# A change to a kernel

A Trainium2 kernel in raw Bass. Each change is traced through the code before it is run; then its result is given, and at the end why.

## The inputs

From the reference program:

~~~python
D_MODEL = 1024
BATCH = 1
SEQ = 256
DEPTH = 2
ROPE_THETA = 10000.0
EPS = 1e-6
LN_EPS = 1e-5
MLA_H = 8
MLA_NOPE = 64
MLA_ROPE = 32
MLA_V = 64
Q_LORA = 256
KV_LORA = 128
ATTN_BLOCK = 128
GDN_H = 4
GDN_DK = 128
GDN_DV = 128
CONV_W = 4
GDN_CHUNK = 64
ML_H = 4
ML_DK = 64
ML_DV = 128
ML_CHUNK = 64
SWA_H = 8
SWA_KV = 2
SWA_D = 64
WINDOW = 128
N_EXPERTS = 64
N_GROUPS = 8
TOPK_GROUPS = 4
TOP_K = 8
D_EXPERT = 256
D_SHARED = 256
ROUTED_SCALE = 2.5
DISPATCH_BLOCK = 128
DN_ALPHA = (2 * DEPTH) ** 0.25
DN_BETA = (8 * DEPTH) ** -0.25
EV_SIZES = (Q_LORA, KV_LORA + MLA_ROPE, GDN_H * GDN_DK, GDN_H * GDN_DK, GDN_H * GDN_DV, GDN_H, GDN_H, GDN_H * GDN_DV)
OD_SIZES = (ML_H * ML_DK, ML_H * ML_DK, ML_H * ML_DV, ML_H, ML_H, ML_H * ML_DV, SWA_H * SWA_D, SWA_KV * SWA_D, SWA_KV * SWA_D)
EV_IN = sum(EV_SIZES)
OD_IN = sum(OD_SIZES)
EV_MIX = MLA_H * MLA_V + GDN_H * GDN_DV
OD_MIX = ML_H * ML_DV + SWA_H * SWA_D
kernel_name = "hybrid_mla_gdn_mlstm_swa_moe_deepnorm"
~~~

The reference program's inputs, by name, type and shape:

~~~text
x: float32 [1, 256, 1024]
positions: int32 [1, 256]
ev_w_in: float32 [1, 1024, 2472]
mla_q_norm: float32 [1, 256]
mla_w_qb: float32 [1, 256, 768]
mla_kv_norm: float32 [1, 128]
mla_w_kvb: float32 [1, 128, 1024]
gdn_conv: float32 [1, 4, 1536]
gdn_a_log: float32 [1, 4]
gdn_dt_bias: float32 [1, 4]
gdn_norm: float32 [1, 128]
ev_w_out: float32 [1, 1024, 1024]
od_w_in: float32 [1, 1024, 2312]
mlstm_b_i: float32 [1, 4]
mlstm_b_f: float32 [1, 4]
mlstm_norm: float32 [1, 512]
swa_sinks: float32 [1, 8]
od_w_out: float32 [1, 1024, 1024]
ln1_g: float32 [2, 1024]
ln1_b: float32 [2, 1024]
router_w: float32 [2, 1024, 64]
router_b: float32 [2, 64]
moe_w_gate: float32 [2, 64, 1024, 256]
moe_w_up: float32 [2, 64, 1024, 256]
moe_w_down: float32 [2, 64, 256, 1024]
shared_w_gate: float32 [2, 1024, 256]
shared_w_up: float32 [2, 1024, 256]
shared_w_down: float32 [2, 256, 1024]
ln2_g: float32 [2, 1024]
ln2_b: float32 [2, 1024]
~~~

## The kernel

This version passes the check below. Parts that the changes do not touch are left out, as marked.

~~~python
from contextlib import ExitStack
import numpy as np
import concourse.bass as bass
from concourse import mybir
F32 = mybir.dt.float32
BF16 = mybir.dt.bfloat16
F32R = mybir.dt.float32r
I32 = mybir.dt.int32
ALU = mybir.AluOpType
ACT = mybir.ActivationFunctionType
AX = mybir.AxisListType
P = 128
D = 1024
S = 256
NT = S // P
KD = D // P
HALF = KD // 2
BANK = 512
N_EXP = 64
# ... lines 20 to 23 left out
FE = 256
KF = FE // P
CAPACITY = 32
# ... lines 27 to 30 left out
MAX_OVER = 64
# ... lines 32 to 36 left out
QUADS = N_EXP // 8
# ... lines 38 to 51 left out
QUARTER = P // 4
CONV_W = 4
LH, LK, LV = 4, 64, 128
# ... lines 55 to 65 left out
def semaphore_groups(made, prefixes):
    return [named(**{n[len(p) + 1:]: sem for n, sem in made.items() if n.startswith(p + "_")}) for p in prefixes]
# ... lines 68 to 73 left out
def zeroed(nc, made):
    numbers = sorted(sem.num for sem in made.values())
    first = numbers[0]
    for i, n in enumerate(numbers):
        if i + 1 == len(numbers) or numbers[i + 1] != n + 1:
            nc.gpsimd.sem_clear(range(first, n + 1))
            first = numbers[i + 1] if i + 1 < len(numbers) else 0
class Chain:
    def __init__(self, eng, sem):
        self.eng, self.sem, self.n = eng, sem, 0
    def __call__(self, instruction):
        self.n += 1
        instruction.then_inc(self.sem, 1)
        self.eng.wait_ge(self.sem, self.n)
def over(ap, axis, n):
    v = ap.unsqueeze(axis)
    shape = list(v.shape)
    shape[axis] = n
    return v.to_broadcast(shape)
def persistent(ctx, nc):
# ... lines 94 to 106 stand in the diff
    k.upto = sb("upto", [P, P])
    k.no_later = sb("no_later", [P, 2 * P])
    k.no_later_T = sb("no_later_T", [P, P])
    k.off_strict = sb("off_strict", [P, P])
    k.block8 = sb("block8", [P, P])
# ... lines 112 to 166 left out
def gain_centred(nc, k, w, t, centre, op):
    return nc.vector.scalar_tensor_tensor(w.resid[:, t, :], w.resid[:, t, :], centre, k.ln[:, 0, :], op, ALU.mult)
def scale_shifted(nc, k, w, t):
    return nc.vector.scalar_tensor_tensor(k.x[:, t, :], w.resid[:, t, :], w.rstd[:, t:t + 1], k.ln[:, 1, :], ALU.mult, ALU.add)
# ... lines 171 to 174 left out
EXPERT_SEMAPHORES = dict(
    experts="router gu0a gu0b gu1a gu1b dn0 dn1 dn_first dn_norm dn_tokens",
    moe="mixed variance1 root1 normed1 tables shared_w shared_wd xT_psum xT dve x_high parts logits scores selected places "
            "table_sb table_dram "
            "table_back shared_up shared_h shared_silu shared_hT_psum shared_hT "
            "match early_match early_gather early_xsel match_bf quad_gates slot_gates gates_read silu h up up_half gather_a gather_b xsel_a xsel_b turned turned_sb "
            "gates matchT half_combined match_turned high low down combined "
            "y_ready sums0 squared0 variance root resid1 centred1 act_ln normed stored eps")
def load_up_half(sp, k, d, layer, par, pair, half, sem):
    sp.dma_start(k.w_up[2 * par + half][:].rearrange("p a k f -> p (a k f)").unsqueeze(1),
                 d.moe_up[layer, bass.ds(pair, 1), :, half].rearrange("i p e n -> p i (e n)")).then_inc(sem, 16)
def load_up_single(sp, k, d, layer, place, pair, which, half, sem):
    own = slice(place * KD * FE, (place + 1) * KD * FE)
    sp.dma_start(k.w_up[2 + half][:].rearrange("p a k f -> p (a k f)")[:, own].unsqueeze(1).unsqueeze(1),
                 d.moe_up[layer, bass.ds(pair, 1), :, half, bass.ds(which, 1)].rearrange("i p e n -> p i e n")).then_inc(sem, 16)
def load_down_half(sp, place, d, layer, double, half, sem):
    sp.dma_start(place.rearrange("p e j n -> p (e j n)").unsqueeze(1),
                 d.moe_down[layer, bass.ds(double, 1), half].rearrange("i p e n -> p i (e n)")).then_inc(sem, 16)
def load_down_part(sp, place, d, layer, double, half, part, sem):
    sp.dma_start(place.rearrange("p e j n -> p (e j n)").unsqueeze(1),
                 d.moe_down[layer, bass.ds(double, 1), half, :, 2 * part:2 * part + 2].rearrange("i p e n -> p i (e n)")
                 ).then_inc(sem, 16)
def load_down_single(sp, place, d, layer, double, half, which, sem):
    sp.dma_start(place[:, :, half * BANK:(half + 1) * BANK],
                 d.moe_down[layer, bass.ds(double, 1), half, :, bass.ds(which, 1)].rearrange("i p e (j n) -> p (i e j) n", j=KF)
                 ).then_inc(sem, 16)
def down_ring(k, half):
    return k.w_down_both[:, 2 * half:2 * half + 2].rearrange("p e j n -> p (e j n)").rearrange("p (e j n) -> p e j n", e=4, j=KF)
def load_early_experts(sp, k, d, layer, x, places_0_1_free):
    sp.dma_start(k.router_w[:], d.router_w[layer].rearrange("(k p) e -> p k e", k=KD)).then_inc(x.router, 16)
    sp.dma_start(k.router_b[:], d.router_b[layer:layer + 1].to_broadcast([P, N_EXP])).then_inc(x.router, 16)
# ... lines 206 to 208 left out
    load_down_half(sp, down_ring(k, 0), d, layer, 1, 0, x.dn0)
def output_and_experts(nc, k, d, layer, x, s, border, chunks, mixer, out=None, fetch_next=None):
# ... lines 211 to 213 left out
    def sb(name, shape, dt=F32):
        nonlocal end
        place, size = end, int(np.prod(shape[1:])) * (2 if dt is BF16 else 4)
        end += -(-size // 32) * 32
        assert end <= SHARED_OFFSET
        return at(name, shape, dt, place)
    w1 = named(**layer_norm_tiles(lambda n, sh: sb(f"mix_{n}", sh), at("mix_resid", [P, NT, D], F32, RESID_OFFSET)))
    w = named(**layer_norm_tiles(sb, at("resid", [P, NT, D], F32, RESID_OFFSET)))
# ... lines 222 to 227 left out
    shared_w = mixer.shared_w if layer else at("shared_weights", [P, 2, KD, FE], F32, SHARED_OFFSET - 8 * KF * D)
    high = at("out_high", [P, D], F32R, SHARED_OFFSET)
    low = at("out_low", [P, D], F32R, SHARED_OFFSET + 4 * D)
    shared_wd = k.mixT[:].rearrange("p (j c) t -> p j (c t)", j=KF)
# ... lines 232 to 234 left out
    hT = at("hT", [P, 2, KF * P], F32, end)
# ... lines 236 to 249 left out
    place = sb("place", [P, NT, N_EXP])
    sh = sb("shared_h", [P, NT, FE])
    ssilu = sb("shared_silu", [P, NT, FE])
    shT = sb("shared_hT", [P, NT, KF, P])
    count = sb("expert_tokens", [MAX_OVER, NT, N_EXP])
# ... lines 255 to 259 left out
    table = sb("table", [MAX_OVER, 4])
    table_i = sb("table_i", [MAX_OVER, 4], I32)
    matchT = sb("matchT", [P, 4, P], F32R)
    assert end <= SHARED_OFFSET - 8 * KF * D
    back_i = at("back_i", [P, MAX_OVER, 4], I32, SHARED_OFFSET + 15 * D)
# ... lines 265 to 272 stand in the diff
    shared_bank = (1, 7)
    def looped(q):
        return not isinstance(q, int)
    def up_bank(i):
        return 6 - i % 2
# ... lines 278 to 286 left out
        half = k.w_up[2 * par + kk // HALF][:].rearrange("p a k f -> p (a k f)")
        return half.rearrange("p (e a k f) -> p e a k f", e=2, a=2, k=HALF)[:, e, :, kk % HALF, :]
    def pe_up(half, par, i, bank, landed, by_tiles=False):
        nc.tensor.wait_ge(gu[par][half], landed)
        for kk in range(half * HALF, (half + 1) * HALF):
            if by_tiles and kk % 2 == 0:
                nc.tensor.wait_ge((s.xsel_a, s.xsel_b)[kk // 2 % 2], 2 * (kk // 4) + 2)
            for e in range(2):
                own = (2 * i + e) * SLOTS
                last = nc.tensor.matmul(k.psum[e * SLOTS:(e + 1) * SLOTS, bank, :], xsel[:, kk, own:own + SLOTS],
                                        up_view(par, e, kk), start=kk == 0, stop=kk == KD - 1)
        return last
    def pe_gather(taken, matched, chunks):
        pe_wait = nc.tensor.wait_ge
        pe_wait(s.match, matched)
        for kk in chunks:
            if kk >= 3:
                pe_wait((s.xsel_a, s.xsel_b)[(kk - 3) % 2], taken + (kk - 3) // 2 + 1)
            for t in range(NT):
                cols = slice(t * 8 * CAPACITY, (t + 1) * 8 * CAPACITY)
                for part in (x_high, x_low):
                    last = nc.tensor.matmul(k.psum[:, gather_bank[kk], cols], part[:, t, kk, :],
                                            match[:, t].rearrange("p e s -> p (e s)"), start=part is x_high, stop=part is x_low)
# ... lines 310 to 314 left out
    def pe_first_gather(t, j):
        for c in range(2):
            cols = slice(c * 8 * CAPACITY, (c + 1) * 8 * CAPACITY)
            for part in (x_high, x_low):
                last = nc.tensor.matmul(k.psum[:, first_bank[j], cols], part[:, t, 2 * j + c, :],
                                        match[:, t].rearrange("p e s -> p (e s)"), start=part is x_high, stop=part is x_low)
        return last
    def pe_gather_two(bank):
        for c in range(4):
            for t in range(NT):
                cols = slice(c * P + t * 2 * CAPACITY, c * P + (t + 1) * 2 * CAPACITY)
                for part in (x_high, x_low):
                    last = nc.tensor.matmul(k.psum[:, bank, cols], part[:, t, 4 * (bank - 4) + c, :],
                                            match[:, t, 0:2, :].rearrange("p e s -> p (e s)"), start=part is x_high,
                                            stop=part is x_low)
        return last
    def two_filled(first):
        return [xsel[:, first:first + 4, 0:P].rearrange("p c (e t s) -> p c t e s", e=2, t=NT)[:, :, t] for t in range(NT)]
# ... lines 333 to 342 left out
    def pe_turn(bank):
        for j in range(KF):
            last = nc.tensor.transpose(k.psum[:, bank, j * P:(j + 1) * P], h[:, j * P:(j + 1) * P], k.ident[:])
        return last
    def pe_turn_match(bank):
        for double in range(2):
            for t in range(NT):
                n = 2 * double + t
                last = nc.tensor.matmul(k.psum[:, bank, n * P:(n + 1) * P],
                                        match_bf[:, t, 4 * double:4 * double + 4].rearrange("p e s -> p (e s)"),
                                        k.ident_bf[:], start=True, stop=True)
        return last
    def pe_unit(places, n):
        for j in range(KF):
            for e in range(4):
                own = j * P + e % 2 * SLOTS + n % 2 * CAPACITY
                last = nc.tensor.matmul(k.psum[e * CAPACITY:(e + 1) * CAPACITY, unit_bank[n], :],
                                        hT[:, e // 2, own:own + CAPACITY], places[e][:, j, :], start=j == 0, stop=j == KF - 1)
        return last
    def pe_combine(double, half, t, begin=False):
        for o in (high, low):
            last = nc.tensor.matmul(k.psum[:, 2 * t + half, :], matchT[:, 2 * double + t, :], o[:, t * BANK:(t + 1) * BANK],
                                    start=begin and o is high, stop=True, skip_group_check=True)
# ... lines 366 to 372 left out
    def pe_pass_down(places, half, bank):
        for j in range(KF):
            for e in range(2):
                last = nc.tensor.matmul(k.psum[e * SLOTS:(e + 1) * SLOTS, bank, :], hT[:, 0, j * P + e * SLOTS:j * P + (e + 1) * SLOTS],
                                        places[e][:, j, half * BANK:(half + 1) * BANK],
                                        start=j == 0, stop=j == KF - 1)
        return last
    def pe_pass_combine(step):
        for o in (high, low):
            for t in range(NT):
                for half in range(2):
                    e = half if step == 0 else 1 - half
                    rows = slice((e * NT + t) * CAPACITY, (e * NT + t + 1) * CAPACITY)
                    last = nc.tensor.matmul(k.psum[:, 2 * t + half, :], matchT[rows, 0, :], o[rows, half * BANK:(half + 1) * BANK],
# ... lines 387 to 390 left out
    dn = [x.dn0, x.dn1]
    def sync(sp):
        mixer.sync(sp)
        mixer.over(sp)
        if layer == 0:
            sp.dma_start(shared_w[:].rearrange("p a k f -> p (a k f)"), d.shared_up[layer]).then_inc(s.shared_w, 16)
        load_down_half(sp, first_down[:], d, layer, 0, 0, x.dn_first)
# ... lines 398 to 401 left out
        sp.wait_ge(s.normed1, NT)
        load_down_part(sp, norm_down, d, layer, 1, 1, 0, x.dn_norm)
        sp.wait_ge(s.xT_psum, 2 * NT)
        sp.wait_ge(s.parts, NT)
        load_down_part(sp, token_down, d, layer, 1, 1, 1, x.dn_tokens)
# ... lines 407 to 445 stand in the diff
            sp.wait_ge(s.combined, UNITS)
            with sp.Fori(0, (n_over + 1) // 2) as i:
                experts = [sp.value_load(k.over_dram[bass.ds(2 * i + j, 1), 0:1], min_val=0,
                                         max_val=N_EXP - 1) for j in range(2)]
                sp.wait_ge(s.combined, i + UNITS + 1)
                for j, e in enumerate(experts):
# ... lines 452 to 455 left out
        if fetch_next is not None:
            fetch_next(sp)
        if out is not None:
# ... lines 459 to 463 left out
    def tensor(pe):
# ... lines 465 to 467 left out
        for t in range(NT):
            mixer.mixed_tile(pe, t)
            for half in range(2):
                output_product(nc, k, t, half, chunks, begin=False).then_inc(s.mixed, 1)
# ... lines 472 to 485 left out
        def shared_up(t, rows):
            for kk in rows:
                last = nc.tensor.matmul(k.psum[:, shared_bank[t], :], k.xT[:, kk, t * P:(t + 1) * P], shared_w[:, :, kk, :],
                                        start=kk == 0, stop=kk == KD - 1)
            return last
        def places(t):
            pe.wait_ge(s.selected, t + 1)
            nc.tensor.matmul(k.psum[:, 3 * t, N_EXP:2 * N_EXP], k.before_bf[:], sel_bf[:, t, :], start=True, stop=True
                             ).then_inc(s.places, 1)
# ... lines 495 to 498 left out
        shared_up(0, range(0, 2))
        turn_x(1)
        logits(1)
        places(0)
        shared_up(0, range(2, 4))
# ... lines 504 to 507 left out
        places(1)
        nc.tensor.matmul(k.psum[0:MAX_OVER, 0, 2 * N_EXP:(2 + NT) * N_EXP], k.ones_bf[:, 0:MAX_OVER],
                         sel_bf[:].rearrange("p t e -> p (t e)"), start=True, stop=True).then_inc(s.places, 1)
        shared_up(0, range(4, 5))
# ... lines 512 to 516 left out
        def shared_down(t, half):
            for j in range(KF):
                nc.tensor.matmul(k.psum[:, 2 * t + half, :], shT[:, t, j, :], shared_wd[:, j, half * BANK:(half + 1) * BANK],
                                 start=False, stop=True, skip_group_check=True)
        def shared_turn():
            pe.wait_ge(s.shared_h, NT)
            for t in range(NT):
                for j in range(KF):
                    last = nc.tensor.transpose(k.psum[:, 7, (t * KF + j) * P:(t * KF + j + 1) * P], sh[:, t, j * P:(j + 1) * P],
                                               k.ident[:])
# ... lines 527 to 536 stand in the diff
        def next_gathered(q):
            pe.wait_ge(s.low, 8 * q + 4)
            pe.wait_ge(s.turned_sb, 4 * q + 3)
            pe_gather(4 * (q + 1), q + 2, range(KD))
            pe.wait_ge(s.quad_gates, q + 2)
            pe.wait_ge(s.match_bf, q + 2)
            pe.wait_ge(s.xsel_b, 4 * q + 7)
            pe_slot_gates().then_inc(s.slot_gates, 1)
        def combine(q, double, n, begin=False):
# ... lines 546 to 566 stand in the diff
            pe.wait_ge(s.quad_gates, 1)
            pe.wait_ge(s.match_bf, 1)
            pe_slot_gates().then_inc(s.slot_gates, 1)
            pe_turn_match(4).then_inc(s.match_turned, 1)
            up(0, 1, 0)
            turn(0, 0)
            up(0, 1, 1)
            pe.wait_ge(s.turned_sb, 1)
            up(0, 2, 0)
# ... lines 576 to 600 stand in the diff
            up(q, 1, 1)
            pe.wait_ge(s.turned_sb, 4 * q + 1)
            up(q, 2, 0)
            turn(q, 1)
# ... lines 605 to 611 stand in the diff
                with pe.If(q == SHARED_DOWN):
                    pe.wait_ge(s.shared_wd, 16)
                    pe.wait_ge(s.shared_hT, 1)
# ... lines 615 to 621 stand in the diff
            up(q, 3, 1)
# ... lines 623 to 636 stand in the diff
        first_quad()
        with pe.Fori(1, QUADS - 1) as q:
            quad(q)
        pe.wait_ge(s.table_dram, 16)
        n_over = pe.value_load(k.over_dram[0:1, 2:3], min_val=0, max_val=MAX_OVER)
        quad(QUADS - 1, final=True)
        for n in (2, 3):
            combine(QUADS - 1, 1, n)
        with pe.If(n_over > 0):
            nc.tensor.transpose(k.psum[:, 6, 0:P], k.ident[:], k.ident[:]).then_inc(s.combined, 1)
            with pe.Fori(0, (n_over + 1) // 2) as i:
                pe.wait_ge(s.match_bf, 2 * i + QUADS + 2)
# ... lines 649 to 651 left out
                pe.wait_ge(s.xsel_a, i + 4 * QUADS + 1)
                pe.wait_ge(s.xsel_b, i + 4 * QUADS + 1)
                pe.wait_ge(gu[1][0], 128 * i + 16 * (PAIRS // 2) + 128)
                pe_up(0, 1, 0, 6, 16 * (PAIRS // 2)).then_inc(s.up_half, 1)
                pe_up(1, 1, 0, 6, 16 * (PAIRS // 2)).then_inc(s.up, 1)
# ... lines 657 to 661 left out
                pe_pass_down(k.w_down[2:4], 1, 7).then_inc(s.down, 1)
# ... lines 663 to 665 left out
                pe_pass_combine(1).then_inc(s.combined, 1)
            nc.tensor.transpose(k.psum[:, 6, 0:P], k.ident[:], k.ident[:]).then_inc(s.y_ready, 1)
    def scalar(act):
# ... lines 669 to 696 left out
        def shared_silu(t):
            act.wait_ge(s.shared_up, t + 1)
            nc.scalar.activation(ssilu[:, t, :], k.psum[:, shared_bank[t], 0:FE], ACT.Silu).then_inc(s.shared_silu, 1)
        def take_selected(taken):
            for c in range(KD // 2):
                act.wait_ge(s.gather_a, taken + c + 1)
                nc.scalar.copy(filled(2 * c), gathered(2 * c)).then_inc(s.xsel_a, 1)
# ... lines 704 to 706 left out
        for j in (0, 2):
            act.wait_ge(s.gather_a, j + 2)
            nc.scalar.copy(first_filled(j, 1), first_gathered(j)).then_inc(s.xsel_a, 2)
        def take_silu(p, i):
            act.wait_ge(s.up, p + 1)
            nc.scalar.activation(silu[:], up_ps(i)[:, 0:FE], ACT.Silu).then_inc(s.silu, 1)
        def take_turned(p, i):
            act.wait_ge(s.turned, p + 1)
            nc.scalar.copy(hT[:, i % 2, :], up_ps(i)[:, 0:FE]).then_inc(s.turned_sb, 1)
# ... lines 716 to 757 stand in the diff
        act.wait_ge(s.table_dram, 16)
        n_over = act.value_load(k.over_dram[0:1, 2:3], min_val=0, max_val=MAX_OVER)
        with act.If(n_over > 0):
            act.dma_start(back_i[:].rearrange("p b c -> p (b c)"),
                          k.over_dram.rearrange("b c -> (b c)").unsqueeze(0).to_broadcast([P, MAX_OVER * 4])
                          ).then_inc(s.table_back, 16)
            with act.Fori(0, (n_over + 1) // 2) as i:
                act.wait_ge(s.gather_a, i + 4 * QUADS + 1)
                for to, of in zip(two_filled(0), two_gathered(4)):
                    last = nc.scalar.copy(to, of)
                last.then_inc(s.xsel_a, 1)
                act.wait_ge(s.up, i + PAIRS + 1)
# ... lines 770 to 772 left out
                nc.scalar.copy(matchT[:, 0, :], k.psum[:, 5, 0:P]).then_inc(s.turned_sb, 1)
                act.wait_ge(s.down, i + UNITS + 1)
# ... lines 775 to 783 left out
        nc.scalar.activation(w.root[:, 0:1], w.squares0[:], ACT.Sqrt, scale=1.0 / D, bias=w.ln_eps[:, 0:1]).then_inc(s.root, 1)
        if out is not None:
# ... lines 786 to 788 left out
            nc.scalar.activation(w.off_mean[:], w.total[:], ACT.Copy, scale=-1.0 / D).then_inc(s.centred1, 1)
# ... lines 790 to 793 left out
            nc.scalar.activation(w.root[:, 1:2], w.squares[:], ACT.Sqrt, scale=1.0 / D, bias=w.ln_eps[:, 0:1]).then_inc(s.root, 1)
# ... lines 795 to 799 left out
    def gpsimd(pool):
# ... lines 801 to 805 left out
        with pool.Fori(1, QUADS) as q:
            pool.wait_ge(s.slot_gates, q)
            gates_of(q)
        pool.wait_ge(s.quad_gates, QUADS)
        for quarter in range(1, P // QUARTER):
            pool.wait_ge(s.tables, 31 + quarter)
            nc.gpsimd.tensor_copy(k.ln[quarter * QUARTER:(quarter + 1) * QUARTER], k.ln[0:QUARTER]).then_inc(s.tables, 1)
        pool.wait_ge(s.tables, 31 + P // QUARTER)
# ... lines 814 to 816 left out
    def vector(dve):
# ... lines 818 to 847 left out
        def shared_h(t):
            dve.wait_ge(s.shared_silu, t + 1)
            nc.vector.tensor_tensor(sh[:, t, :], ssilu[:, t, :], k.psum[:, shared_bank[t], FE:2 * FE],
                                    ALU.mult).then_inc(s.shared_h, 1)
# ... lines 852 to 864 left out
        def place_of(t):
            dve.wait_ge(s.places, t + 1)
            step(nc.vector.scalar_tensor_tensor(place[:, t, :], k.psum[:, 3 * t, N_EXP:2 * N_EXP], 1.0, sel[:, t, :],
                                                ALU.add, ALU.mult))
        def first_match(t, done):
            nc.vector.tensor_tensor(match[:, t], over(k.slot_no[:], 1, 8), over(place[:, t, 0:8], 2, CAPACITY),
# ... lines 871 to 881 left out
        def match_matrix(q):
            slot = over(over(k.slot_no[:], 1, 8), 1, NT)
            places = over(place[:, :, 0:8] if q is None else place[:, :, bass.ds(8 * q, 8)], 3, CAPACITY)
            if q is not None:
                nc.vector.tensor_tensor(match[:], slot, places, ALU.is_equal).then_inc(s.match, 1)
            nc.vector.tensor_tensor(match_bf[:], slot, places, ALU.is_equal).then_inc(s.match_bf, 1)
        def take_selected(taken, c):
            dve.wait_ge(s.gather_b, taken + c + 1)
            nc.vector.tensor_copy(filled(2 * c + 1), gathered(2 * c + 1)).then_inc(s.xsel_b, 1)
        def read_slot_gates():
            nc.vector.tensor_reduce(slot_gate[:], k.psum[:, 7, 0:12].rearrange("p (j c) -> p j c", j=4), AX.X,
                                    ALU.add).then_inc(s.gates_read, 1)
        def first_selected(j):
            dve.wait_ge(s.gather_b, j + 1)
            nc.vector.tensor_copy(first_filled(j, 1), first_gathered(j)).then_inc(s.xsel_b, 2)
# ... lines 897 to 911 left out
        def overflow_table():
            dve.wait_ge(s.places, NT + 1)
            step(nc.vector.tensor_copy(flat(count[:]), k.psum[0:MAX_OVER, 0, 2 * N_EXP:(2 + NT) * N_EXP]))
            step(nc.vector.tensor_scalar(over1[:], count[:], CAPACITY + 0.5, None, ALU.is_gt))
            for n in range(2, P // CAPACITY):
                step(nc.vector.tensor_scalar(over2[:], count[:], n * CAPACITY + 0.5, None, ALU.is_gt))
# ... lines 918 to 930 left out
            step(nc.vector.tensor_scalar(table[:, 0:1], table[:, 0:1], N_EXP - 1.0, None, ALU.min))
            nc.vector.tensor_copy(table_i[:], table[:]).then_inc(s.table_sb, 1)
        def gated_h(q, i):
            dve.wait_ge(s.silu, 4 * q + i + 1)
            if i == 0:
# ... lines 936 to 945 stand in the diff
            gated_h(q, 3)
            if not final:
                for c in range(KD // 2):
                    take_selected(4 * (q + 1), c)
# ... lines 950 to 970 stand in the diff
                with dve.If(q == SHARED_UP):
                    dve.wait_ge(s.shared_hT_psum, 1)
                    nc.vector.tensor_copy(shT[:].rearrange("p t j c -> p (t j c)"), k.psum[:, 7, :]).then_inc(s.shared_hT, 1)
        gated_h(0, 0)
# ... lines 975 to 989 stand in the diff
        quad(QUADS - 1, final=True)
        dve.wait_ge(s.table_dram, 16)
        n_over = dve.value_load(k.over_dram[0:1, 2:3], min_val=0, max_val=MAX_OVER)
        with dve.If(n_over > 0):
            dve.wait_ge(s.table_back, 16)
            nc.vector.tensor_copy(back[:], back_i[:]).then_inc(s.gates, 1)
            dve.wait_ge(s.gates, 2)
            dve.wait_ge(s.combined, UNITS + 1)
            slot = over(k.slot_no[:], 1, NT)
            with dve.Fori(0, (n_over + 1) // 2) as i:
                experts = [dve.value_load(k.over_dram[bass.ds(2 * i + j, 1), 0:1], min_val=0,
                                          max_val=N_EXP - 1) for j in range(2)]
                dve.wait_ge(s.combined, i + UNITS + 1)
                for j, e in enumerate(experts):
                    nc.vector.tensor_scalar(shifted[:, :, j], place[:, :, bass.ds(e, 1)].rearrange("p t o -> p (t o)"),
                                            back[:, bass.ds(2 * i + j, 1), 1], None, ALU.subtract
                                            ).then_inc(s.match, 1)
                    dve.wait_ge(s.match, 4 * i + 2 * j + QUADS + 1)
# ... lines 1008 to 1010 left out
                    dve.wait_ge(s.match, 4 * i + 2 * j + QUADS + 2)
                    nc.vector.tensor_copy(quad_gates[:, :, j, :], gate_parts[:, :, bass.ds(e, 1), :].rearrange("p t o c -> p t (o c)")
                                          ).then_inc(s.match_bf, 1)
                dve.wait_ge(s.gather_a, i + 4 * QUADS + 1)
                nc.vector.tensor_reduce(slot_gate[:, 0:1], k.psum[:, 7, 0:3], AX.X, ALU.add).then_inc(s.gates_read, 1)
                for to, of in zip(two_filled(4), two_gathered(5)):
                    last = nc.vector.tensor_copy(to, of)
                last.then_inc(s.xsel_b, 1)
                dve.wait_ge(s.silu, i + PAIRS + 1)
                dve.wait_ge(s.gates_read, i + QUADS + 1)
# ... lines 1021 to 1026 left out
        dve.wait_ge(s.tables, 32 + P // QUARTER - 1)
        for half in range(2):
            cols = slice(half * BANK, (half + 1) * BANK)
            dve.wait_ge(s.combined, UNITS - 3 + 2 * half)
            step(nc.vector.scalar_tensor_tensor(w.resid[:, 0, cols], k.x[:, 0, cols], ALPHA, k.psum[:, half, :], ALU.mult, ALU.add,
                                                accum_out=w.sums0[:, half:half + 1]))
        nc.vector.tensor_scalar(w.off_mean0[:], w.sums0[:, 0:1], w.sums0[:, 1:2], -1.0 / D, ALU.add, ALU.mult).then_inc(s.sums0, 1)
        dve.wait_ge(s.sums0, 1)
        def residual1():
            for half in range(2):
                dve.wait_ge(s.combined, UNITS - 2 + 2 * half)
                residual(nc, k, w, 1, half).then_inc(s.resid1, 1)
        if out is not None:
            residual1()
        centred0 = xsel[:, 2:4, :].rearrange("p a b -> p (a b)")
        step(nc.vector.scalar_tensor_tensor(centred0, w.resid[:, 0, :], w.off_mean0[:, 0:1], k.ln[:, 0, :], ALU.add, ALU.mult))
        dve.wait_ge(s.root, 1)
        step(nc.vector.reciprocal(w.rstd[:, 0:1], w.root[:, 0:1]))
        nc.vector.scalar_tensor_tensor(k.x[:, 0, :], centred0, w.rstd[:, 0:1], k.ln[:, 1, :], ALU.mult, ALU.add).then_inc(s.normed, 1)
        if out is None:
            for half in range(2):
                dve.wait_ge(s.combined, UNITS - 2 + 2 * half)
# ... lines 1049 to 1058 left out
        if out is None:
            scale_shifted(nc, k, w, 1).then_inc(s.normed, 1)
        else:
            for half in range(2):
                part = slice(half * BANK, (half + 1) * BANK)
                nc.vector.scalar_tensor_tensor(k.x[:, 1, part], w.resid[:, 1, part], w.rstd[:, 1:2], k.ln[:, 1, part], ALU.mult,
# ... lines 1065 to 1089 left out
def channel_chunk(nc, k, c, place):
    w = columns_of(k, 1 + c // GH)
    for kk in range(KD):
        last = nc.tensor.matmul(place, w[:, kk, (c % GH) * P:(c % GH + 1) * P], k.xT[:, kk, :],
# ... lines 1094 to 1105 left out
def even_first_loads(sp, k, d, first):
    xT, w0 = k.xT[:].rearrange("p k t -> p (k t)"), latent_columns(k)
    for quarter, here in enumerate((first.in_0, first.in_1, first.in_2, first.in_3)):
# ... lines 1109 to 1113 left out
def attention_tensor(nc, pe, s, k, a, meanwhile=None):
    for t in range(NT):
# ... lines 1116 to 1127 left out
        if meanwhile is not None:
            meanwhile(t)
        for half in range(2):
# ... lines 1131 to 1138 left out
        for half in range(2):
# ... lines 1140 to 1148 left out
def attention_scalar(nc, act, s, k, a, meanwhile=None):
    for t in range(NT):
# ... lines 1151 to 1155 left out
        if a.sinks is not None:
            act.wait_ge(s.sunk, t + 1)
            nc.scalar.activation(a.sunk[:], a.sunk[:], ACT.Exp).then_inc(s.sink_exp, 1)
        if meanwhile is not None:
            meanwhile(t)
        for half in range(2):
# ... lines 1162 to 1166 left out
def attention_vector(nc, dve, step, s, k, a, meanwhile=None):
    for t in range(NT):
        keys = (t + 1) * P
        for b in range(4):
# ... lines 1171 to 1173 left out
            first, other = a.in_bank[b]
            nc.vector.tensor_tensor(a.pr[:, first:other + 1:other - first, 0:keys],
# ... lines 1176 to 1185 left out
        for half in range(2):
# ... lines 1187 to 1197 left out
        for half in range(2):
# ... lines 1199 to 1231 left out
def even_mixer(nc, k, d, e, first, x, border, s, m, g):
# ... lines 1233 to 1326 left out
    def sync(sp):
# ... lines 1328 to 1330 left out
        sp.dma_start(e.a_log[:], d.gdn_a_log.to_broadcast([P, GH])).then_inc(k.s_gdn_w, 16)
        sp.dma_start(e.dt_bias[:], d.gdn_dt_bias.to_broadcast([P, GH])).then_inc(k.s_gdn_w, 16)
        for i, sem in enumerate((s.w1, s.w2, k.s_gv_w)):
            sp.dma_start(slot(1 + i), d.ev_columns[i]).then_inc(sem, 16)
# ... lines 1335 to 1338 left out
        sp.dma_start(k.x[:], d.x.rearrange("b (t p) n -> p (b t) n", p=P)).then_inc(first.x, 16)
        sp.dma_start(e.o_gain[:], d.gdn_norm.to_broadcast([P, GD])).then_inc(k.s_gain, 16)
        for i, src in enumerate((d.ln1_g, d.ln1_b)):
            sp.dma_start(k.ln[:, i, :], src[0:1].to_broadcast([P, D])).then_inc(k.s_out_w, 16)
        for half, (used, n) in enumerate(((s.g_psum, QK_CHUNKS), (s.g_psum, G_CHUNKS))):
            sp.wait_ge(used, n)
# ... lines 1345 to 1348 left out
    def tensor(pe):
# ... lines 1350 to 1359 left out
        pe.wait_ge(first.in_3, 32)
# ... lines 1361 to 1455 left out
        def pair(t, i):
            tok = slice(t * P, (t + 1) * P)
            half = [slice(t * P + c * HALF_T, t * P + (c + 1) * HALF_T) for c in range(2)]
            lhs, rhs = ((kT, kbT), (kbT, kT), (kT, qT))[i]
            for h in range(H):
                if i == 2:
                    last = nc.tensor.matmul(k.psum[:, 4 * t + 3, h * P:(h + 1) * P], lhs[:, h, tok], rhs[:, h, tok],
                                            start=True, stop=True)
                    continue
                for c in range(2):
                    last = nc.tensor.matmul(k.psum[rows[c], 4 * t + 2 * i, h * HALF_T:(h + 1) * HALF_T], lhs[:, h, half[c]],
                                            rhs[:, h, half[c]], start=True, stop=True)
                if i == 1:
                    last = nc.tensor.matmul(k.psum[rows[1], 4 * t + 2, HC + h * HALF_T:HC + (h + 1) * HALF_T],
                                            lhs[:, h, half[1]], rhs[:, h, half[0]], start=True, stop=True)
            last.then_inc(g.pair_psum, 1)
# ... lines 1472 to 1580 left out
        output_product(nc, k, 0, 0, ATTENTION, begin=True)
# ... lines 1582 to 1590 left out
        output_product(nc, k, 0, 1, ATTENTION, begin=True)
# ... lines 1592 to 1597 left out
        output_product(nc, k, 1, 0, ATTENTION, begin=True)
# ... lines 1599 to 1613 left out
    def scalar(act):
# ... lines 1615 to 1703 left out
        def take_turned(i, t):
            act.wait_ge(g.T_psum, 3 * t + i + 1)
            nc.scalar.copy((qT, kT, kbT)[i][:, :, t * P:(t + 1) * P], heads(bank((6, 4, 2)[i] + t))).then_inc(g.T_a, 1)
# ... lines 1707 to 1788 left out
    def vector(dve, step):
# ... lines 1790 to 1952 left out
        dve.wait_ge(first.x, 16)
# ... lines 1954 to 1961 left out
    def sb(name, shape, dt=F32):
        return ctx.enter_context(nc.sbuf_tensor(f"ev_{name}", shape, dt))
# ... lines 1964 to 1987 left out
def odd_mixer(nc, k, d, x, moe, border, p, w, m):
# ... lines 1989 to 2042 left out
    def first_loads(sp):
        sp.wait_ge(border.cleared, 1)
        for i, src in enumerate((d.mlstm_b_i, d.mlstm_b_f)):
            sp.dma_start(k.gate_bias[:, i:i + 1], src.rearrange("o h -> h o")).then_inc(p.bias, 16)
        sp.wait_ge(moe.up, PAIRS - 1)
        sp.dma_start(columns_of(k, 1), win[:, :, OD_SQ:OD_SK]).then_inc(p.sq_w, 16)
        sp.dma_start(columns_of(k, 0), win[:, :, 0:OD_V]).then_inc(p.qk_w, 16)
        sp.wait_ge(moe.down, UNITS - 2)
        sp.dma_start(kv_w[:, :, 0:KV], win[:, :, OD_SK:OD_END]).then_inc(p.kv_w, 16)
        sp.dma_start(kv_w[:, :, KV:KVG], win[:, :, OD_GATES:OD_O]).then_inc(p.kv_w, 16)
    def sync(sp):
        sp.wait_ge(moe.up, PAIRS)
# ... lines 2055 to 2057 left out
        sp.dma_start(m_gain[:], d.mlstm_norm.to_broadcast([P, C])).then_inc(p.small, 16)
        sp.dma_start(sinks[:], d.swa_sinks.to_broadcast([P, WH])).then_inc(p.small, 16)
        for i, src in enumerate((d.ln1_g, d.ln1_b)):
            sp.dma_start(k.ln[:, i, :], src[1:2].to_broadcast([P, D])).then_inc(p.out_w, 16)
# ... lines 2062 to 2064 left out
        for half, used in enumerate((w.v_psum, w.o_psum)):
            sp.wait_ge(used, NT)
# ... lines 2067 to 2069 left out
        sp.dma_start(shared_w[:].rearrange("p a k f -> p (a k f)"), d.shared_up[1]).then_inc(moe.shared_w, 16)
    def tensor(pe):
# ... lines 2072 to 2117 left out
        pe.wait_ge(p.gates_read, 1)
# ... lines 2119 to 2151 left out
        output_product(nc, k, 0, 0, WINDOWED, begin=True)
        pe.wait_ge(m.pairs, H)
        for t in range(NT):
            for h in range(H):
                place = k.psum[:, 4 + 2 * t + h // 2, (h % 2) * (LV + 1):(h % 2 + 1) * (LV + 1)]
                for kt in range(t + 1):
                    first = S if kt else t * P
                    last = nc.tensor.matmul(place, weights[:, h, first:first + P], v1[:, kt, h, :], start=kt == 0, stop=kt == t)
            last.then_inc(m.out_psum, 1)
        output_product(nc, k, 0, 1, WINDOWED, begin=True)
        output_product(nc, k, 1, 0, WINDOWED, begin=True)
# ... lines 2163 to 2245 left out
    def vector(dve, step):
        dve.wait_ge(border.cleared, 1)
        step(nc.vector.memset(off[:], 0.0))
        half, own = WD // 2, slice(MLA_R // 2, None)
# ... lines 2250 to 2263 left out
        nc.vector.engine_nop().then_inc(p.gates_read, 1)
# ... lines 2265 to 2270 left out
        def meanwhile(t):
# ... lines 2272 to 2279 left out
            else:
# ... lines 2281 to 2284 left out
                for h in range(H):
                    for u in range(NT):
                        place = slice(S, S + P) if u else slice(0, P)
# ... lines 2288 to 2318 left out
def decoder_trunk(nc, d):
    with ExitStack() as ctx:
# ... lines 2321 to 2325 left out
        *even, first = semaphore_groups(made_mixer, EVEN_SEMAPHORES)
# ... lines 2327 to 2401 left out
~~~

## The check

Each version is built for the chip and then run in the instruction-level simulator with its race detector on. The run must end, and the outputs must be finite and agree with the reference within bounds. A version can fail by a data race, a semaphore race, a deadlock, NaN or inf, wrong values, a read of memory that it has not written, or a refusal by the build. The simulator fills memory that was never written with NaN and refuses most reads of bytes that still belong to an earlier tile.

## Change 1, to the kernel above

~~~diff
--- before.py
+++ after.py
@@ -94,13 +94,13 @@
     def sb(name, shape, dt=F32):
         return ctx.enter_context(nc.sbuf_tensor(name, shape, dt))
     k = named()
-    k.x = sb("x_tokens", [P, NT, D])
+    k.norm_tokens = sb("norm_and_tokens", [P, 2, NT, D])
+    k.ln, k.x = k.norm_tokens[:, 0], k.norm_tokens[:, 1]
     k.xT = sb("x_transposed", [P, KD, S])
     k.w_up_both = sb("w_up_ring", [P, 4, 2, KD, FE])
     k.w_up = [k.w_up_both[:, i] for i in range(4)]
     k.w_down_both = sb("w_down_ring", [P, 4, KF, D])
     k.w_down = [k.w_down_both[:, i] for i in range(4)]
-    k.ln = sb("ln_gain_bias", [P, 2, D])
     k.mixT = sb("mixed_transposed", [P, KD, S])
     k.cos = sb("rope_cos", [P, NT, MLA_R // 2 + WD // 2])
     k.sin = sb("rope_sin", [P, NT, MLA_R // 2 + WD // 2])
@@ -265,8 +265,10 @@
     back = at("back", [P, MAX_OVER, 4], F32, SHARED_OFFSET + 13 * D)
     shifted = at("shifted", [P, NT, 2], F32, SHARED_OFFSET + 14 * D)
     first_down = at("first_down", [P, 4, KF, BANK], F32, SHARED_OFFSET)
-    norm_down, token_down = [ap.rearrange("p a n -> p (a n)").rearrange("p (e j n) -> p e j n", e=2, j=KF) for ap in (k.ln[:], k.x[:])]
+    third_down = k.norm_tokens[:].rearrange("p i a n -> p (i a n)").rearrange("p (e j n) -> p e j n", e=4, j=KF)
+    norm_down, token_down = third_down[:, 0:2], third_down[:, 2:4]
     ring_down = [[down_ring(k, half)[:, e] for e in range(4)] for half in range(2)]
+    third_ring_down = [[third_down[:, e] for e in range(4)], ring_down[1]]
     last_ps = k.psum[:, 7, :]
     gather_bank = (6, 4, 7, 6, 4, 7, 6, 4)
     first_bank = (6, 4, 5, 7)
@@ -407,39 +409,48 @@
         def refill_up(p, i, half):
             sp.wait_ge((s.up_half, s.up)[half], p - 1)
             load_up_half(sp, k, d, layer, i % 2, p, half, gu[i % 2][half])
-        def refill_down(double, half, used):
+        def refill_down(double, half, used, place=None, sem=None):
             sp.wait_ge(s.down, used)
-            load_down_half(sp, down_ring(k, half), d, layer, double, half, dn[half])
+            load_down_half(sp, down_ring(k, half) if place is None else place, d, layer, double, half, dn[half] if sem is None else sem)
         for p in (2, 3):
             for half in range(2):
                 refill_up(p, p, half)
-        refill_up(4, 4, 0)
+        for half in range(2):
+            refill_up(4, 4, half)
         refill_down(2, 1, 4)
-        refill_up(4, 4, 1)
-        refill_up(5, 5, 0)
-        refill_up(5, 5, 1)
+        for half in range(2):
+            refill_up(5, 5, half)
         refill_up(6, 6, 0)
         refill_down(2, 0, 6)
-        sp.wait_ge(s.down, 8)
-        for i, src in enumerate((d.ln2_g, d.ln2_b)):
-            sp.dma_start(k.ln[0:QUARTER, i, :], src[layer:layer + 1].to_broadcast([QUARTER, D])).then_inc(s.tables, 16)
-        def refills(q, final=False):
-            refill_up(4 * q + 2, 2, 1)
+        refill_up(6, 6, 1)
+        refill_down(3, 0, 8, third_down, x.dn_norm)
+        def refills(q):
             for half in range(2):
                 refill_up(4 * q + 3, 3, half)
-            if not final:
-                refill_up(4 * q + 4, 0, 0)
-            for half in range(2):
-                refill_down(2 * q + 1, half, 8 * q + 2 + 2 * half)
-        with sp.Fori(1, QUADS - 1) as q:
-            refills(q)
+            refill_up(4 * q + 4, 0, 0)
+            refill_down(2 * q + 2, 0, 8 * q + 2)
             refill_up(4 * q + 4, 0, 1)
+            refill_down(2 * q + 1, 1, 8 * q + 4)
             for half in range(2):
                 refill_up(4 * q + 5, 1, half)
             refill_up(4 * q + 6, 2, 0)
-            for half in range(2):
-                refill_down(2 * q + 2, half, 8 * q + 6 + 2 * half)
-        refills(QUADS - 1, final=True)
+        with sp.Fori(1, QUADS - 2) as q:
+            refills(q)
+            refill_down(2 * q + 3, 0, 8 * q + 6, third_down, x.dn_norm)
+            refill_up(4 * q + 6, 2, 1)
+            refill_down(2 * q + 2, 1, 8 * q + 8)
+        q = QUADS - 2
+        refills(q)
+        sp.wait_ge(s.down, 8 * q + 6)
+        for i, src in enumerate((d.ln2_g, d.ln2_b)):
+            sp.dma_start(k.ln[0:QUARTER, i, :], src[layer:layer + 1].to_broadcast([QUARTER, D])).then_inc(s.tables, 16)
+        refill_up(4 * q + 6, 2, 1)
+        refill_down(2 * q + 2, 1, 8 * q + 8)
+        q = QUADS - 1
+        for half in range(2):
+            refill_up(4 * q + 3, 3, half)
+        for half in range(2):
+            refill_down(2 * q + 1, half, 8 * q + 2 + 2 * half)
         sp.wait_ge(s.table_dram, 16)
         n_over = sp.value_load(k.over_dram[0:1, 2:3], min_val=0, max_val=MAX_OVER)
         with sp.If(n_over > 0):
@@ -527,10 +538,11 @@
             last.then_inc(s.shared_hT_psum, 1)
         def up(q, i, half):
             pe_up(half, i % 2, i, up_bank(i), 16 * (2 * q + i // 2 + 1)).then_inc((s.up_half, s.up)[half], 1)
-        def next_up(q):
-            pe.wait_ge(s.xsel_a, 4 * q + 8)
-            pe.wait_ge(s.xsel_b, 4 * q + 8)
-            pe_up(0, 0, 0, 6, 16 * (2 * q + 3)).then_inc(s.up_half, 1)
+        def next_up(q, half):
+            if half == 0:
+                pe.wait_ge(s.xsel_a, 4 * q + 8)
+                pe.wait_ge(s.xsel_b, 4 * q + 8)
+            pe_up(half, 0, 0, 6, 16 * (2 * q + 3)).then_inc((s.up_half, s.up)[half], 1)
         def turn(q, i):
             pe.wait_ge(s.h, 4 * q + i + 1)
             pe_turn(up_bank(i)).then_inc(s.turned, 1)
@@ -546,21 +558,22 @@
             half, t = n // 2, n % 2
             pe.wait_ge(s.low, 8 * q + 4 * double + n + 1)
             pe_combine(double, half, t, begin=begin).then_inc(s.combined, 1)
-        def down(q, double, places, landed, begin=False, final=False):
+        def first_two(q, double, places, landed):
             pe.wait_ge(s.turned_sb, 4 * q + 2 * double + 2)
-            for n in range(4):
-                if n % 2 == 0:
-                    for sem, count in landed[n // 2]:
-                        pe.wait_ge(sem, count)
-                if n == 1:
-                    pe.wait_ge(s.matchT, q + 1)
-                if final and n == 2:
-                    combine(q, double, 0)
-                    combine(q, double, 1)
-                pe_unit(places[n // 2], n).then_inc(s.down, 1)
-                if n == 2 and not final:
-                    combine(q, double, 0, begin=begin)
-                    combine(q, double, 1, begin=begin)
+            for sem, count in landed[0]:
+                pe.wait_ge(sem, count)
+            pe_unit(places[0], 0).then_inc(s.down, 1)
+            pe.wait_ge(s.matchT, q + 1)
+            pe_unit(places[0], 1).then_inc(s.down, 1)
+        def third(places, landed):
+            for sem, count in landed[1]:
+                pe.wait_ge(sem, count)
+            pe_unit(places[1], 2).then_inc(s.down, 1)
+        def last_two(q, double, places, landed, begin=False):
+            third(places, landed)
+            for n in range(2):
+                combine(q, double, n, begin=begin)
+            pe_unit(places[1], 3).then_inc(s.down, 1)
         def first_quad():
             pe_up(0, 0, 0, 6, 16, by_tiles=True).then_inc(s.up_half, 1)
             pe_up(1, 0, 0, 6, 16, by_tiles=True).then_inc(s.up, 1)
@@ -576,25 +589,28 @@
             turn(0, 1)
             shared_up(0, range(5, 6))
             pe.wait_ge(s.matchT, 1)
-            down(0, 0, [[first_down[:, e] for e in range(4)], ring_down[1]], [[(x.dn_first, 16)], [(x.dn1, 16)]], begin=True)
+            places, landed = [[first_down[:, e] for e in range(4)], ring_down[1]], [[(x.dn_first, 16)], [(x.dn1, 16)]]
+            first_two(0, 0, places, landed)
             up(0, 2, 1)
+            last_two(0, 0, places, landed, begin=True)
             pe.wait_ge(s.low, 3)
             up(0, 3, 0)
             turn(0, 2)
-            shared_up(0, range(6, KD)).then_inc(s.shared_up, 1)
             up(0, 3, 1)
             next_gathered(0)
             turn(0, 3)
-            next_up(0)
+            next_up(0, 0)
+            shared_up(0, range(6, KD)).then_inc(s.shared_up, 1)
+            pe.wait_ge(s.gates_read, 2)
+            places, landed = [ring_down[0], third_ring_down[0]], [[(x.dn0, 16)], [(x.dn_norm, 16), (x.dn_tokens, 16)]]
+            first_two(0, 1, places, landed)
             pe.wait_ge(s.shared_h, 1)
-            combine(0, 0, 2, begin=True)
-            combine(0, 0, 3, begin=True)
-            pe.wait_ge(s.gates_read, 2)
-            down(0, 1, [ring_down[0], [place[:, e] for place in (norm_down, token_down) for e in range(2)]],
-                 [[(x.dn0, 16)], [(x.dn_norm, 16), (x.dn_tokens, 16)]])
+            for n in (2, 3):
+                combine(0, 0, n, begin=True)
+            next_up(0, 1)
+            last_two(0, 1, places, landed)
         def quad(q, final=False):
-            landed = lambda double: [[(dn[half], 16 * (2 * q + double))] for half in range(2)]
-            up(q, 0, 1)
+            landed = [[(dn[0], 16 * (q + 1))], [(dn[1], 32 * q)]]
             pe.wait_ge(s.low, 8 * q - 1)
             up(q, 1, 0)
             turn(q, 0)
@@ -605,7 +621,9 @@
             pe_turn_match(7).then_inc(s.match_turned, 1)
             for n in (2, 3):
                 combine(q - 1, 1, n)
-            down(q, 0, ring_down, landed(0))
+            first_two(q, 0, ring_down, landed)
+            up(q, 2, 1)
+            last_two(q, 0, ring_down, landed)
             if looped(q):
                 with pe.If(q == SHARED_UP):
                     shared_up(1, range(KD)).then_inc(s.shared_up, 1)
@@ -615,7 +633,6 @@
                     for t in range(NT):
                         for half in range(2):
                             shared_down(t, half)
-            up(q, 2, 1)
             pe.wait_ge(s.low, 8 * q + 3)
             up(q, 3, 0)
             turn(q, 2)
@@ -623,14 +640,23 @@
             if not final:
                 next_gathered(q)
                 turn(q, 3)
-                next_up(q)
             for n in (2, 3):
                 combine(q, 0, n)
             if final:
                 turn(q, 3)
+                landed = [[(dn[0], 16 * (q + 2))], [(dn[1], 16 * (2 * q + 1))]]
+                first_two(q, 1, ring_down, landed)
+                for n in range(2):
+                    combine(q, 1, n)
+                third(ring_down, landed)
+                pe_unit(ring_down[1], 3).then_inc(s.down, 1)
             else:
+                next_up(q, 0)
                 pe.wait_ge(s.gates_read, q + 2)
-            down(q, 1, ring_down, landed(1), final=final)
+                landed = [[(x.dn_norm, 16 * (q + 1))], [(dn[1], 16 * (2 * q + 1))]]
+                first_two(q, 1, third_ring_down, landed)
+                next_up(q, 1)
+                last_two(q, 1, third_ring_down, landed)
             if looped(q):
                 with pe.If(q == SHARED_UP):
                     shared_turn()
@@ -716,42 +742,48 @@
         def take_match(q, bank):
             act.wait_ge(s.match_turned, q + 1)
             nc.scalar.copy(matchT[:].rearrange("p i n -> p (i n)"), k.psum[:, bank, :]).then_inc(s.matchT, 1)
-        def take_high(q, double, first=False):
+        def take_high(q, double, up_next=None):
             for n in range(4):
                 t, unit = n % 2, 8 * q + 4 * double
-                act.wait_ge(s.down, 2 if first and n == 0 else unit + n + 1)
+                if n == 2 and up_next is not None:
+                    take_silu(*up_next)
+                first = not looped(q) and q == 0 and n < 2
+                act.wait_ge(s.down, 2 if first and not double else unit + n + 1)
                 if n >= 2:
                     act.wait_ge(s.combined, unit + n - 1)
+                elif first and double:
+                    act.wait_ge(s.combined, n + 3)
                 nc.scalar.copy(high[:, t * BANK:(t + 1) * BANK], k.psum[:, unit_bank[n], :]).then_inc(s.high, 1)
-        def pair(q, i, final=False):
-            p = 4 * q + i
-            take_silu(p, i)
-            if i == 3 and not final:
+        def last_pair(q, final=False):
+            take_silu(4 * q + 3, 3)
+            if not final:
                 take_selected(4 * (q + 1))
-            take_turned(p, i)
+            take_turned(4 * q + 3, 3)
+            if not looped(q) and q == 0:
+                shared_silu(0)
+            take_high(q, 1, None if final else (4 * q + 4, 0))
         def quad(q, final=False):
-            pair(q, 0)
-            pair(q, 1)
+            take_turned(4 * q, 0)
+            take_silu(4 * q + 1, 1)
+            take_turned(4 * q + 1, 1)
             act.wait_ge(s.combined, 8 * q)
             take_match(q, 7)
-            take_high(q, 0)
+            take_high(q, 0, (4 * q + 2, 2))
             if looped(q):
                 with act.If(q == SHARED_UP):
                     shared_silu(1)
-            pair(q, 2)
-            pair(q, 3, final=final)
-            take_high(q, 1)
+            take_turned(4 * q + 2, 2)
+            last_pair(q, final=final)
         take_silu(0, 0)
         take_match(0, 4)
         take_turned(0, 0)
-        pair(0, 1)
+        take_silu(1, 1)
+        take_turned(1, 1)
         act.wait_ge(s.table_sb, 1)
         act.dma_start(k.over_dram, table_i[:]).then_inc(s.table_dram, 16)
-        take_high(0, 0, first=True)
-        pair(0, 2)
-        shared_silu(0)
-        pair(0, 3)
-        take_high(0, 1)
+        take_high(0, 0, (2, 2))
+        take_turned(2, 2)
+        last_pair(0)
         with act.Fori(1, QUADS - 1) as q:
             quad(q)
         quad(QUADS - 1, final=True)
@@ -936,10 +968,12 @@
                 dve.wait_ge(s.gates_read, q + 1)
             nc.vector.scalar_tensor_tensor(h[:], silu[:], slot_gate[:, i:i + 1], up_ps(i)[:, FE:2 * FE], ALU.mult,
                                            ALU.mult).then_inc(s.h, 1)
-        def take_low(q, double):
+        def take_low(q, double, h_next=None):
             for n in range(4):
                 t = n % 2
                 own = slice(t * BANK, (t + 1) * BANK)
+                if n == 2 and h_next is not None:
+                    gated_h(*h_next)
                 dve.wait_ge(s.high, 8 * q + 4 * double + n + 1)
                 nc.vector.tensor_tensor(low[:, own], k.psum[:, unit_bank[n], :], high[:, own], ALU.subtract).then_inc(s.low, 1)
         def last_pair(q, final=False):
@@ -950,21 +984,21 @@
                 dve.wait_ge(s.slot_gates, q + 2)
                 dve.wait_ge(s.h, 4 * q + 4)
                 read_slot_gates()
-            take_low(q, 1)
+            if not looped(q) and q == 0:
+                shared_h(0)
+            take_low(q, 1, None if final else (q + 1, 0))
         def next_match(q):
             dve.wait_ge(s.match_turned, q + 1)
             match_matrix(q + 1)
         def quad(q, final=False):
-            gated_h(q, 0)
             dve.wait_ge(s.turned, 4 * q + 1)
             gated_h(q, 1)
-            take_low(q, 0)
+            take_low(q, 0, (q, 2))
             if looped(q):
                 with dve.If(q == SHARED_UP):
                     shared_h(1)
             if not final:
                 next_match(q)
-            gated_h(q, 2)
             dve.wait_ge(s.turned, 4 * q + 3)
             last_pair(q, final=final)
             if looped(q):
@@ -975,15 +1009,13 @@
         overflow_table()
         dve.wait_ge(s.turned, 1)
         gated_h(0, 1)
-        take_low(0, 0)
+        take_low(0, 0, (0, 2))
         next_match(0)
-        gated_h(0, 2)
-        shared_h(0)
         dve.wait_ge(s.turned, 3)
         last_pair(0)
         with dve.Fori(1, QUADS - 1) as q:
             quad(q)
-        dve.wait_ge(s.down, 8)
+        dve.wait_ge(s.down, 8 * (QUADS - 2) + 6)
         for t in range(NT):
             step(nc.vector.tensor_tensor(k.x[:, t, :], x_high[:, t].rearrange("p k c -> p (k c)"),
                                          x_low[:, t].rearrange("p k c -> p (k c)"), ALU.add))
~~~

### Trace

1. The diff, hunk by hunk.
 - persistent: `k.ln` and `k.x` become the two halves of one `[P, 2, NT, D]` tensor.
 - views: `third_down` (e=4) covers both halves; `third_ring_down` is added.
 - sync: refills are reordered. Half 0 of odd doubles goes to `third_down` on `x.dn_norm`, and the ln2 loads move to quad 6.
 - tensor helpers: `next_up(q, half)`; `down` splits into `first_two`, `third`, `last_two`.
 - tensor bodies: second halves of `up` sit between units, and the q=0 combines 2,3 move after `first_two`.
 - scalar: `take_silu` moves inside `take_high`, with new `combined` waits.
 - vector: `gated_h` moves inside `take_low`, `shared_h(0)` moves, and the k.x rebuild waits for down 54.

2. Space and shapes. The old tensors held 2·1024 floats each; the new one holds 4096. `third_down` is 4·2·512 = 4096 floats, so it fits exactly. Its first 2048 are `k.ln` and its last 2048 are `k.x`, so `norm_down` and `token_down` name the same bytes as before. There is no growth.

3. Do the dn counts match the loads? With QUADS=8:
 - dn0: the early load of double 1 gives 16, `refill_down(2,0,6)` 32, then doubles 4..14 for q=1..6 reach 128, and double 15 reaches 144. PE waits 16(q+1): 32 at q=1 (double 2), 128 at q=7 (double 14), then 16(q+2)=144.
 - dn1: double 0 gives 16, double 2 gives 32, and so on to double 15 at 240. PE waits 32q = 32 and 16(2q+1) = 48 at q=1, and 224 and 240 at q=7.
 - dn_norm: 16, then double 3 gives 32. The loop q=1..5 loads doubles 5..13, ending at 112. PE waits 16(q+1): 32 at q=1, 112 at q=6.
 All agree. Each load is issued only after the units that waited for its predecessor, so no two DMAs fill one count.

4. Is a place refilled while still read? At q=0, ring 0 serves units 5,6 (wait down 6), ring 1 serves units 3,4 (wait 4), and third serves 7,8 (wait 8). Later, ring 0 serves 8q+1,2 (wait 8q+2), third serves 8q+5,6 (wait 8q+6), and ring 1 has waits 8q+4 and 8q+8. In quad 7 ring 0 is reloaded after down 58 and ring 1 after 60. Each wait covers the last reader.

5. Does the in-order SP queue deadlock? For q=1, SP waits in order: up_half 6, up 6, up_half 7, down 10, up 7, down 12, up_half 8, up 8, up_half 9, down 14, up 9, down 16. PE produces up_half 6, up 6, up_half 7, down 9–10, up 7, down 11–12, up_half 8, up 8, up_half 9, down 13–14, up 9, down 15–16. The orders coincide. At q=0, after the waits for the refills of pairs 2 and 3, they are up_half 3, up 3, down 4, up_half 4, up 4, up_half 5, down 6, up 5, down 8, again PE's order. For q=6 the last up load is pair 30, and q=7 adds pair 31. No cycle appears.

6. ln2 loads and k.x rebuild. The last third reader is unit 54 (q=6, double 13). SP waits `8*q+6` = 54, and DVE waits `8*(QUADS-2)+6` = 54. Pool copies quarters after tables reaches 32, which comes from those DMAs. All writes follow the reads.

7. ACT and `silu`. `take_silu(4q+2)` follows `take_turned(4q+1)`, whose turn waited for h 4q+2; `take_silu(4q+4)` follows `take_turned(4q+3)`. The silu reader is finished each time. `hT[0]` is rewritten by `take_turned(4q+2)` only after all of `take_high(q,0)` saw down 8q+4, and likewise across quads.

8. DVE and `h`. `gated_h(q,2)` now precedes low n=2. Has turn(q,1) finished reading h? high 8q+2 was waited for, that came after down, and `first_two` waited for turned_sb 4q+2. For `gated_h(q+1,0)` the same chain gives turned_sb 4q+4. Its gates_read q+2 comes from the preceding `read_slot_gates` on the same engine, with a wait.

9. High and low at q=0, double 1. `combine(0,0,2)` and `(0,0,3)` now come after units 5,6, so down 5 no longer implies them. The added `act.wait_ge(s.combined, n + 3)` waits 3 and 4, exactly those combines. DVE's low writes follow high 5 and 6. For q≥1 the combines still precede `first_two(q,1)`. `high` overlaps `first_down` at SHARED_OFFSET; n=0 and n=1 wait down 2, after both its readers, so that overlap closes too.

10. Could q=0 hang? PE finishes `shared_up(0)` before units 5,6 and then waits shared_h 1. ACT runs `shared_silu(0)` after `take_turned(3)` and before any high of double 1; DVE then runs `shared_h(0)` before its lows. Neither needs the pending combines. Bank 1 is started anew by combine 2 only after shared_h read it.

11. PSUM banks. `unit_bank` is left out; the low 8q+3 wait before `up(q,3,0)` in bank 5 points at unit 2 there. `up(q,2,1)` and `next_up(q,1)` write bank 6, idle until s.up is raised. `first_two` still waits turned_sb for bank 5, and gates_read precedes units of double 1. Unit 3 still follows combines 0,1, and their low waits.

12. Bank 7 after `shared_turn`: DVE's shT copy now comes after `gated_h(q+1,0)`, so turn(q+1,0) no longer orders it. Before `pe_turn_match(7)`, however, PE runs turn(q+1,1), needing `gated_h(q+1,1)`, which follows the copy on DVE. The same order gives low 8(q+1) for unit banks. This closes.

13. ACT at n=2 waits for up 4q+5 while PE is between units. PE runs `next_up(q,1)` before `third` and needs only a loaded weight, whose SP waits are already met. ACT then takes high 7, and DVE gets silu first. In the final quad both `up_next` and `h_next` are None, and that quad keeps the combine-before-third order.

14. Overflow pass. Its down waits are partly left out, while dn0's total changed from 240 to 144. The printed wait `128 * i + 16 * (PAIRS // 2) + 128` on `gu[1][0]` counts eight DMAs per trip, matching four up and four down single loads, so a dn total seems not to be used. The gu[1][0] total of 256 is unchanged.

15. Next-layer loads wait up 31, 32 and down 62; the final units on ring 0 are still 61,62. Nothing failing was found. The riskiest access is high's overwrite at q=0, closed by the `n + 3` wait. The forecast is a pass, with remaining doubt in the left-out lines.

Verdict before the run: it passes the check (chance of passing: 87 in 100).

### Result

The version passed the check. It also gave the right result on a Trainium2 chip.

## Why change 1 passed

A near version read memory that it had not written, or went out of bounds:

~~~text
RuntimeError: Attempt to read data for sbuf tensor moe0_first_down_243 (id: 230) accessed memory that's potentially conflicting with
  - moe0_out_high_207 (line 213, 
~~~

From that version to this one:

~~~diff
--- before.py
+++ after.py
@@ -748,8 +748,9 @@
                 if n == 2 and up_next is not None:
                     take_silu(*up_next)
-                act.wait_ge(s.down, unit + n + 1)
+                first = not looped(q) and q == 0 and n < 2
+                act.wait_ge(s.down, 2 if first and not double else unit + n + 1)
                 if n >= 2:
                     act.wait_ge(s.combined, unit + n - 1)
-                elif not looped(q) and q == 0 and double:
+                elif first and double:
                     act.wait_ge(s.combined, n + 3)
                 nc.scalar.copy(high[:, t * BANK:(t + 1) * BANK], k.psum[:, unit_bank[n], :]).then_inc(s.high, 1)
~~~

`high` starts at `SHARED_OFFSET`, where `first_down` also starts. In quad 0 the units n=0 and n=1 of double 0 both take their weights from `first_down`. Copy n=0 of `take_high(0, 0, (2, 2))` writes 2048 bytes per partition there, exactly expert 0, j=0 of `first_down`, which `pe_unit(places[0], 1)` still reads.

`act.wait_ge(s.down, 2 if first and not double else unit + n + 1)` holds the copy until both units are done. The `low` writes to the next bytes follow `s.high`, so they inherit that wait. The kernel before the change had `2 if first and n == 0` for the same purpose.

The near version waited for `unit + n + 1`, which is 1 at n=0, so the copy could run after the first unit alone. Its message names a read of `moe0_first_down_243` against `moe0_out_high_207`; after down 1 the only reader of `first_down` left is the second unit, so that unit is the reader. The rule comes from the message and the description of the check: most reads of bytes taken over by another tensor are refused. The overlap and the count come from the code.

The second risk is the moved combines. At double 1 of quad 0, `down` no longer implies combines 2 and 3, which read `high`. `act.wait_ge(s.combined, n + 3)` gives 3 and 4 and restores that order. Both near and final versions have it; no run without it is shown.

The trace in hindsight. The forecast was right. Step 9 decided it: it found both the overlap ("n=0 and n=1 wait down 2, after both its readers") and the `n + 3` wait. Step 15 ranked the `combined` wait as riskiest, while the near run broke at the down 2 wait.

Step 1 is false in "Half 0 of odd doubles goes to `third_down` on `x.dn_norm`". That holds for doubles 3 to 13; double 1 and double 15 load half 0 into `down_ring(k, 0)` on dn0, as step 3 counts. The last sentence of step 13 holds only for double 1 of the final quad: its double 0 still runs `take_high(q, 0, (4 * q + 2, 2))`, `take_low(q, 0, (q, 2))` and `last_two`, where `third` comes before the combines.

The first 16 on dn1 in step 3, the unit banks in step 11 and the overflow waits in step 14 rested on left-out lines. The pass shows no fault there on the tested input; it does not show that the overflow branch ran.

To carry over. When the wait of a copy into overlaid memory is rewritten or its neighbours are reordered, count the last reader of the tensor underneath, not only the producer of the copied bank: here the first copy needs down 2, although its own data is ready at down 1.
